# A change to a kernel

A Trainium2 kernel in Tile. Each change is traced through the code before it is run; then its result is given, and at the end why.

## The inputs

From the reference program:

~~~python
D_MODEL = 2048
BATCH = 1
SEQ = 256
DEPTH = 1
A_HEAD_DIM = 128
A_WIDTH = D_MODEL // 2
A_HEADS = A_WIDTH // A_HEAD_DIM
A_CHUNK = 64
B_HEAD_DIM = 128
B_WIDTH = D_MODEL // 2
B_HEADS = B_WIDTH // B_HEAD_DIM
Q_BLOCK = 128
D_FF = -(-(8 * D_MODEL) // (3 * 256)) * 256
N_IN = 4 * A_WIDTH + 3 * B_WIDTH + B_HEADS + 2 * D_MODEL
RMS_EPS = 1e-6
CHUNK = 64
N_META = 16
D_RWKV = 1024
RWKV_HEAD = 64
N_RWKV_HEADS = D_RWKV // RWKV_HEAD
D_DECAY_LORA = 64
D_AAA_LORA = 64
D_CONV = 1024
CONV_GROUP = 64
CONV_WIDTH = 3
LNX_EPS = 64e-5
RW_COLS = 4 * D_RWKV + D_DECAY_LORA + D_AAA_LORA
CV_COLS = 4 * D_CONV
IN_COLS = RW_COLS + CV_COLS
D_MIX = D_RWKV + D_CONV
_drawn_inputs = setup_inputs
def setup_inputs(seed=0):
    out = dict(first_inputs(seed))
    for name, value in second_inputs(seed + 1).items():
        if name != "x":
            out[name + "_2"] = value
    return out
def setup_inputs(seed=0):
    import zlib
    import numpy as np
    out = dict(_drawn_inputs(seed))
    spreads = {}
    factors = {'hgrn_norm_w': 4.455,
     'norm_mix_post': 2.983,
     'norm_ffn_pre': 3.057,
     'norm_ffn_post': 13.102,
     'w_lora_up_2': 5.448,
     'a0_2': 7.629,
     'k_k_2': 200.0,
     'k_a_2': 5.451,
     'lnx_g_2': 19.465,
     'lnx_b_2': 200.0,
     'b_fox_f': 5.033}
    for name, (base, spread) in spreads.items():
        noise = np.random.default_rng([zlib.crc32(name.encode()), seed]).standard_normal(out[name].shape)
        drawn = base * np.exp(spread * noise) if base else spread * noise
        out[name] = __import__('jax').numpy.asarray(drawn.astype(out[name].dtype))
    for name, factor in factors.items():
        out[name] = (out[name] * factor).astype(out[name].dtype)
    return out
~~~

## The kernel

This version passes the check below. Parts that the changes do not touch are left out, as marked.

~~~python
import math
from contextlib import ExitStack
import concourse.bass as bass
import concourse.tile as tile
from concourse import mybir
from concourse._compat import with_exitstack
from concourse.masks import make_identity
F32 = mybir.dt.float32
F32R = mybir.dt.float32r
U8 = mybir.dt.uint8
AF = mybir.ActivationFunctionType
ALU = mybir.AluOpType
AX = mybir.AxisListType
P = 128
D = 2048
S = 256
NM = 16
L = S + NM
KT = D // P
# ... lines 20 to 24 left out
WCH = 1024
# ... lines 26 to 29 left out
def bc_mid(ap, n):
    s = list(ap.shape)
    return ap.unsqueeze(1).to_broadcast([s[0], n] + s[1:])
# ... lines 33 to 41 left out
):
# ... lines 43 to 46 left out
    wpool = ctx.enter_context(tc.tile_pool(name="wpool", bufs=4))
    apool = ctx.enter_context(tc.tile_pool(name="apool", bufs=1))
    ps_acc = ctx.enter_context(tc.tile_pool(name="ps_acc", bufs=6, space=PSUM))
    ps_mix = ctx.enter_context(tc.tile_pool(name="ps_mix", bufs=2, space=PSUM))
    dram = ctx.enter_context(tc.tile_pool(name="dram", bufs=1, space=bass.MemoryType.DRAM))
# ... lines 52 to 79 left out
    mm_last = [None]
    def split(hi, lo, src, eng=dve):
        return (
            act.copy(hi, src),
            eng.tensor_tensor(lo, src, hi.bitcast(F32), ALU.subtract),
        )
# ... lines 86 to 90 left out
    hold = []
    pos = [0, 0]
    def plan_super(w2, c0, ncol, kts, ch=2):
        for k in range(0, len(kts), ch):
            plan.append((w2, kts[k], min(ch, len(kts) - k), c0, ncol))
# ... lines 96 to 98 left out
    def load_chunk():
        w2, k0, nk, c0, ncol = plan[pos[0]]
        pos[0] += 1
        st = wpool.tile([P, WCH], F32, name="st", bufs=3)
        n = nk * ncol
        nc.sync.dma_start(
            st[:, :n].rearrange("p (k n) -> p k n", n=ncol),
            w2[k0 * P:(k0 + nk) * P, c0:c0 + ncol].rearrange("(k p) n -> p k n", p=P),
        )
        loaded.append((st[:, :n], ncol))
    def issue_chunk():
# ... lines 110 to 112 left out
        wh, wl = (wpool.tile([P, WCH], F32R, name=name)[:, :st.shape[1]] for name in ("wh", "wl"))
        with ExitStack() as es:
            while hold:
                es.enter_context(tc.issue_after(hold.pop().ins))
            share = behind[0] is not None and queue and pos[0] % 3 == 0
            splits.append(split(wh, wl, st, pool if share else dve))
        ready.append(tuple(w.rearrange("p (k n) -> p k n", n=ncol) for w in (wh, wl)))
    def next_chunk(k0, c0, ncol):
        _, pk, nk, pc, pn = plan[pos[1]]
        assert (pk, pc, pn) == (k0, c0, ncol), (plan[pos[1]], k0, c0, ncol)
# ... lines 123 to 126 left out
    def feat_super(c0, ncol, nkt, hilo, n, evac):
        groups = [(m, min(P, ncol - m)) for m in range(0, ncol, P)]
        accs = [acc_bank() for _ in groups]
        k0 = 0
        while k0 < nkt:
            nk, (wh, wl) = next_chunk(k0, c0, ncol)
            ops = [hilo(k0 + k) for k in range(nk)]
# ... lines 134 to 145 stand in the diff
            pump(rate[0])
    def tok_super(c0, kts, hilo, evac, ncol=512):
        accs = [acc_bank()[:, :ncol] for _ in range(2)]
        nkt = len(kts)
        k0 = 0
        while k0 < nkt:
            nk, (wh, wl) = next_chunk(kts[k0], c0, ncol)
# ... lines 153 to 159 stand in the diff
                    pe.matmul(a, lo, wh[:, k, :], start=False, stop=False)
                    pe.matmul(a, hi, wl[:, k, :], start=False, stop=last)
            k0 += nk
            pump(rate[0])
        for tb, a in enumerate(accs):
            evac(tb, a)
    FC = 344
    OUT1_KT = list(range(8, KT)) + list(range(4))
    OUT2_KT = list(range(4, 8))
    ALL_KT = list(range(KT))
# ... lines 170 to 198 left out
    kpool = ctx.enter_context(tc.tile_pool(name="kpool", bufs=1, side="right"))
    mixers = ExitStack()
    cb1 = mixers.enter_context(tc.tile_pool(name="cb1", bufs=1, side="right"))
    tpool = mixers.enter_context(tc.tile_pool(name="tpool", bufs=1, side="right"))
    def T(i, dt=F32):
        t = tpool.tile([P, 2048], dt, name=f"t{i}")
# ... lines 205 to 210 stand in the diff
    prow = scr.tile([P, 2, P], F32, name="prow", tag="qe1", bufs=1)
    pcol = const.tile([P, 2, P], F32)
    pool.memset(prow, 0.0)
    rows = {}
    fill = [0, 0]
    def add_rows(key, ap, g):
        n = ap.shape[0]
        nc.gpsimd.dma_start(prow[fill[g]:fill[g] + n, g, :], ap)
        rows[key] = (g, fill[g])
# ... lines 220 to 222 left out
    def pv(key, i, n=1):
        g, o = rows[key]
        return pcol[:, g, o + i:o + i + n]
# ... lines 226 to 229 left out
    xt = [T(i) for i in (6, 7)]
    def load_x(c0, n):
        for tb in range(2):
            cs = slice(c0, c0 + n)
            nc.sync.dma_start(xt[tb][:, cs], x2d[tb * P:(tb + 1) * P, cs])
    pre_row = scr.tile([16, P], F32, name="pre_row", tag="qe0", bufs=1)
    nc.scalar.dma_start(pre_row, r128(norm_mix_pre[0]))
    add_rows("mix_post", r128(norm_mix_post[0]), 0)
    add_rows("ffn_pre", r128(norm_ffn_pre[0]), 0)
    add_rows("ffn_post", r128(norm_ffn_post[0]), 0)
    add_rows("in_g", r128(norm_in_g[0]), 0)
# ... lines 241 to 243 left out
    load_chunk()
    load_x(512, 512)
    load_chunk()
    load_x(1024, 1024)
    pre_col = cb1.tile([P, 16], F32)
# ... lines 249 to 256 stand in the diff
        for j in range(2):
            for tb in range(2):
                k = 2 * kp + j
                pe.transpose(
                    b[:, j * S + tb * P:j * S + (tb + 1) * P], xt[tb][:, k * P:(k + 1) * P], ident
                )
# ... lines 263 to 269 stand in the diff
        x_pair(kp)
        issue_chunk()
    x_pairs = [2]
    def h_ops0(k):
        while x_pairs[0] < min(KT // 2, k // 2 + 3):
            x_pair(x_pairs[0])
# ... lines 276 to 282 stand in the diff
    xT_dram = dram.tile([2, P, 8, S], F32, name="xT_dram")
    dg = cb1.tile([P, S], F32)
    dg_last = [None]
    def inv_norm(dst, src):
        q = act.activation(dst, src, AF.Sqrt, scale=1.0 / D, bias=eps_r)
        dve.reciprocal(dst, dst)
        return q
    def spread(r2):
        dg_last[0] = dve.tensor_tensor(
            dg.rearrange("p (b t) -> p b t", t=P), bc_mid(ident, 2), bc(r2, P), ALU.mult
# ... lines 293 to 297 left out
        for tb in range(2):
# ... lines 299 to 303 left out
    def row_scales():
        xsq = T(2)
        for tb in range(2):
            act.activation(xsq, xt[tb], AF.Square, accum_out=ssq[:, tb:tb + 1])
            yield
        inv_norm(rst, ssq)
        for _ in range(2):
            yield
        act.copy(rr1, spread(rst))
        while x_pairs[0] < KT // 2:
# ... lines 314 to 317 left out
    queue.append(row_scales())
# ... lines 319 to 345 left out
    def block_upper(lev):
        nb = P // lev
        bd = scr.tile([P, P], F32, name="bd", tag="z")
# ... lines 349 to 360 left out
    def level_masks():
        prev = block_upper(32)
        for li, lev in enumerate(LEVELS):
            bd = block_upper(lev)
            mt = scr.tile([P, P], F32, name="mt", tag="pt")
# ... lines 366 to 368 left out
            pool.tensor_tensor(mv, mv, iv, ALU.add)
            if lev == 1:
                pool.tensor_tensor(mt[:, P - 1:], mt[:, P - 1:], ident[:, P - 1:], ALU.add)
# ... lines 372 to 374 left out
    queue.append(level_masks())
# ... lines 376 to 381 left out
    def params():
# ... lines 383 to 385 left out
        dve.tensor_scalar(omu, pv("mu", 0, 33), -1.0, 1.0, ALU.mult, ALU.add)
        dve.tensor_scalar(oka, pv("k_a", 0, 8), -1.0, 1.0, ALU.mult, ALU.add)
        dve.tensor_tensor(lbt[:, 0, :], pv("lb0", 0, 8), pv("lb1", 0, 8), ALU.max)
        dve.tensor_tensor(lbt[:, 1, :], pv("lb0", 0, 8), lbt[:, 0, :], ALU.subtract)
        dve.tensor_tensor(lbt[:, 2, :], pv("lb1", 0, 8), lbt[:, 0, :], ALU.subtract)
        act.activation(lbt[:, 1:3, :], lbt[:, 1:3, :], AF.Exp)
        dve.tensor_tensor(lbt[:, 2, :], lbt[:, 1, :], lbt[:, 2, :], ALU.add)
        dve.reciprocal(lbt[:, 2, :], lbt[:, 2, :])
        dve.tensor_tensor(lbt[:, 3, :], lbt[:, 1, :], lbt[:, 2, :], ALU.mult)
        dve.tensor_scalar(lbt[:, 4, :], lbt[:, 3, :], -1.0, 1.0, ALU.mult, ALU.add)
        yield
    queue.append(params())
    def feat_section(c0, evac):
        for s in range(2):
            feat_super(c0 + 512 * s, 512, KT, h_ops0, S, lambda i, ps, s=s: evac(4 * s + i, ps))
    bk = T8(0)
    feat_section(5120, lambda j, ps: dve.tensor_tensor(bk[:, j, :], ps, rr1, ALU.mult))
    bq = T8(1)
    feat_section(4096, lambda j, ps: dve.tensor_tensor(bq[:, j, :], ps, rr1, ALU.mult))
    bv = T(2).rearrange("p (b n) -> p b n", n=1024)
    fz = cb1.tile([P, 5, 2, NH], F32)
    def ev_bv(s, tb, ps):
        n = min(FC, 1024 - FC * s)
        act.activation(bv[:, tb, FC * s:FC * s + n], ps[:, :n], AF.Copy, scale=rst[:, tb:tb + 1])
        if n < FC:
            act.activation(fz[:, 0, tb, :], ps[:, n:], AF.Copy, scale=rst[:, tb:tb + 1])
    for s in range(3):
        tok_super(
            6144 + FC * s, list(range(KT)), h_ops, lambda tb, ps, s=s: ev_bv(s, tb, ps), ncol=FC
        )
    crep = T8(8)
    ob = T8(9)
    oa = T8(10)
# ... lines 419 to 425 left out
    def fox():
        dve.tensor_tensor(fz[:, 0], fz[:, 0], bc_mid(bfox, 2), ALU.add)
        act.activation(fz[:, 1], fz[:, 0], AF.Abs)
        act.activation(fz[:, 2], fz[:, 1], AF.Exp, scale=-1.0)
# ... lines 430 to 434 left out
        for tb in range(2):
            pe.transpose(b[:NH, tb * P:(tb + 1) * P], fz[:, 4, tb, :], ident)
        fc = scr.tile([NH, 2, S], F32, name="fc", tag="qe0", bufs=1)
        dve.memset(fc[:, 0, :], 1.0)
        dve.tensor_tensor_scan(fc[:, 1, :], fc[:, 0, :], b[:NH, :S], 0.0, ALU.mult, ALU.add)
# ... lines 440 to 445 left out
        def scores(hd):
            b = banks[hd] = mix_bank()
            pe.matmul(b[:, 0:P], bq[:, hd, 0:P], bk[:, hd, 0:P], start=True, stop=True)
            pe.matmul(b[:, P:3 * P], bq[:, hd, P:S], bk[:, hd, :], start=True, stop=True)
        def maxima(hd):
            b = banks.pop(hd)
            lg = lgs[hd] = scr.tile([P, 3 * P], F32, name="lg", tag="lg")
# ... lines 453 to 455 left out
            dve.tensor_tensor(lgd, lgd, bc_mid(cmask, 2), ALU.add)
            st8 = sts[hd] = scr.tile([P, 8], F32, name="st8")
# ... lines 458 to 469 left out
        def turn(hd):
# ... lines 471 to 474 left out
            pt = pts[hd] = scr.tile([P, 3 * P], F32, name="pt", tag="pt")
            act.copy(pt, b[:, :3 * P])
        def values(hd):
# ... lines 478 to 481 left out
            act.copy(ob[:, hd, :], b[:, :S])
        yield from pipeline([scores, maxima, normalise, turn, values], NH)
    queue.append(fox())
    ka = T8(3)
    ba = T8(4)
    def ev_af(j, ps):
        sgn = scr.tile([P, S], F32, name="sgn", tag="pt")
        z = scr.tile([P, S], F32, name="z")
        dve.tensor_tensor(z, ps, rr1, ALU.mult)
        act.activation(ka[:, j, :], z, AF.Sigmoid, scale=-1.0)
        act.activation(sgn, z, AF.Sigmoid)
        pool.tensor_scalar(ka[:, j, :], ka[:, j, :], lbt[:, 4, j:j + 1], None, ALU.mult)
        pool.tensor_scalar(ba[:, j, :], sgn, lbt[:, 4, j:j + 1], lbt[:, 3, j:j + 1], ALU.mult, ALU.add)
    feat_section(1024, ev_af)
    def log_decay():
        for j in range(0, NH, 2):
            with tc.issue_after(exp_last[0].ins):
                act.activation(ba[:, j:j + 2, :], ba[:, j:j + 2, :], AF.Ln)
            yield
            for i in range(4):
                sl = ba[:, j + i // 2, (i % 2) * P:(i % 2 + 1) * P]
                dve.tensor_tensor_scan(sl, ones, sl, 0.0, ALU.mult, ALU.add)
    queue.append(log_decay())
    aq = T8(5)
    feat_section(0, lambda j, ps: dve.tensor_tensor(aq[:, j, :], ps, rr1, ALU.mult))
    va = T(6).rearrange("p (b n) -> p b n", n=1024)
    ga_s = T8(7)
    hgrn_last = [None]
    def hgrn():
        qes = [scr.tile([P, 4, S], F32, name=f"qe{i}", bufs=1) for i in range(2)]
        kes = [scr.tile([P, 4, S], F32, name=f"ke{i}", bufs=1) for i in range(2)]
        sc8 = T(8)
        scs = sc8[:, :1024].rearrange("p (b h n) -> p b h n", b=2, h=4)
# ... lines 515 to 518 left out
        for g in range(2):
            hs = slice(4 * g, 4 * g + 4)
            bsc = None
            for lev in [128, 64, 32] + LEVELS:
# ... lines 523 to 526 left out
                bb, qq, kk = v(ba[:, hs, :]), v(aq[:, hs, :]), v(ka[:, hs, :])
# ... lines 528 to 530 left out
                lo = slice(0, lev)
                hi = slice(lev, 2 * lev) if lev == 128 else slice(lev - 1, 2 * lev)
                if lev == 128:
                    act.activation(q2[:, :, hi], bb[:, :, hi], AF.Exp)
                else:
                    pool.tensor_tensor(
                        q2[:, :, hi], bb[:, :, hi], anc.to_broadcast([P, nb, lev + 1]), ALU.subtract
                    )
                    act.activation(q2[:, :, hi], q2[:, :, hi], AF.Exp)
                pool.tensor_tensor(k2[:, :, lo], anc.to_broadcast([P, nb, lev]), bb[:, :, lo], ALU.subtract)
                act.activation(k2[:, :, lo], k2[:, :, lo], AF.Exp)
                dve.tensor_tensor(q2[:, :, hi], q2[:, :, hi], qq[:, :, hi], ALU.mult)
                dve.tensor_tensor(k2[:, :, lo], k2[:, :, lo], kk[:, :, lo], ALU.mult)
                yield
                if lev == 128:
# ... lines 546 to 548 left out
                    act.copy(scx, b.rearrange("p (h n) -> p h n", n=P))
                    yield
                    continue
                if lev >= 32:
                    for tb in range(2):
                        b = mix_bank()
                        b4 = b.rearrange("p (h n) -> p h n", n=P)
                        for n0 in range(0, P, 2 * lev):
# ... lines 557 to 563 left out
                            act.copy(scs[r, tb, :, c], b4[r, :, c])
# ... lines 565 to 567 left out
                for tb in range(2):
# ... lines 569 to 572 left out
                    dve.copy_predicated(
                        scs[:, tb], bc_mid(lmask[:, li, :], 4), b.rearrange("p (h n) -> p h n", n=P)
                    )
                yield
            dk = scr.tile([P, 2, 4], F32, name="dk")
            dve.tensor_tensor(
                dk.rearrange("p b h -> p h b"), aq[:, hs, P - 1::P], ka[:, hs, P - 1::P], ALU.mult
# ... lines 580 to 582 left out
            dve.tensor_tensor(
                scs[:, :, :, P - 1], scs[:, :, :, P - 1], b[:, :8].rearrange("p (b h) -> p b h", h=4), ALU.add
            )
            yield
            for tb in range(2):
# ... lines 588 to 595 left out
                st8 = scr.tile([P, 12], F32, name="hst")
                on = scr.tile([P, 4, P], F32, name="on", tag="lg")
                for h in range(4):
                    act.activation(on[:, h, :], b[:, h * P:(h + 1) * P], AF.Square, accum_out=st8[:, h:h + 1])
                hgrn_last[0] = act.activation(st8[:, 4:8], st8[:, 0:4], AF.Sqrt, scale=1.0 / P, bias=eps_r)
# ... lines 601 to 607 left out
                dve.scalar_tensor_tensor(
                    oa[:, hs, ts], b2.rearrange("p (h n) -> p h n", n=P), pv("hnw", 0),
# ... lines 610 to 612 left out
    queue.append(hgrn())
    for s in range(2):
        tok_super(
            2048 + 512 * s, list(range(KT)), h_ops,
            lambda tb, ps, s=s: act.activation(
                va[:, tb, 512 * s:512 * s + 512], ps, AF.Copy, scale=rst[:, tb:tb + 1]
            ),
        )
    def ev_ag(j, ps):
        z = scr.tile([P, S], F32, name="z")
        dve.tensor_tensor(z, ps, rr1, ALU.mult)
        act.activation(ga_s[:, j, :], z, AF.Sigmoid)
        pool.tensor_tensor(ga_s[:, j, :], ga_s[:, j, :], z, ALU.mult)
    feat_section(3072, ev_ag)
    def gate_tiles(i0, i1, c0):
        t = [T8(i0), T8(i1)]
        for s in range(4):
            feat_super(
                c0 + 512 * s, 512, KT, h_ops, S,
                lambda i, ps, s=s: dve.tensor_tensor(t[s // 2][:, (4 * s + i) % 8, :], ps, rr1, ALU.mult),
            )
        return t
# ... lines 635 to 644 stand in the diff
            with tc.issue_after(hgrn_last[0].ins):
                act.activation(gb_t[1][:, ks, :], gb_t[1][:, ks, :], AF.Sigmoid)
            yield
    drain()
    queue.append(pre_b())
    ga_t = gate_tiles(2, 8, 7176)
    drain()
    def ev_up(tiles, j, ps):
        t = tiles[j // 8][:, j % 8, :]
        dve.tensor_tensor(t, t, ps, ALU.mult)
# ... lines 655 to 678 stand in the diff
    def ev_merge(j, ps):
# ... lines 680 to 688 stand in the diff
        def tile_of(tiles, j, n=1):
            return tiles[j // 8][:, j % 8:j % 8 + n, :]
        def products(j):
            y, r = tile_of(y_tiles, j)[:, 0], tile_of(res, j)[:, 0]
            t = acc2 if j == 0 else scr.tile([P, 2, S], F32, name="sq2", bufs=2)
            dve.tensor_tensor(t[:, 1, :], y, r, ALU.mult)
            act.activation(t[:, 0, :], y, AF.Square)
            if j > 0:
                pool.tensor_tensor(acc2, acc2, t, ALU.add)
        def sums(t, first, final):
            for tb in range(2):
                pe.matmul(
                    last[tb][:, 0:1], t[:, tb * P:(tb + 1) * P], ones[:, 0:1], start=first, stop=final
                )
        def ev(j, ps):
            sq = acc if j == 0 else scr.tile([P, S], F32, name="sq", bufs=4)
            q = act.activation(sq, ps, AF.Square)
            if j == 0:
                with tc.issue_after(q.ins):
                    act.preload_act_table(AF.Sqrt)
            if j >= KT - 4:
                if not late:
                    last.extend((mix_bank(), mix_bank()))
                    sums(acc, True, False)
                else:
                    sums(late[-1][2], False, False)
                late.append((j, ps, sq))
                return
            act.activation(tile_of(y_tiles, j)[:, 0], ps, AF.Copy, scale=pv(wkey, j))
            queue.append(gather(j, sq))
        def gather(j, sq):
            products(j)
            if j > 0:
                pool.tensor_tensor(acc, acc, sq, ALU.add)
            yield
        rows = {}
        def finish():
            sums(late[-1][2], False, True)
            for tb in range(2):
                q = act.activation(
                    rt[:, tb:tb + 1], last[tb][:, 0:1], AF.Sqrt, scale=1.0 / D, bias=eps_r
                )
            dve.reciprocal(rt, rt)
            rows["ps"] = spread(rt)
            hold[:] = [q, dg_last[0]]
            for j, ps, _ in late:
                dve.tensor_scalar(tile_of(y_tiles, j)[:, 0], ps, pv(wkey, j), None, ALU.mult)
            rows["sb"] = scr.tile([P, S], F32, name="rr", bufs=1)
            queue.append(next_scale())
        def merge(k0, n, eng, row):
            y, r = tile_of(y_tiles, k0, n), tile_of(res, k0, n)
            dve.tensor_tensor(y, y, bc_mid(row, n), ALU.mult)
# ... lines 741 to 747 stand in the diff
        def ops(k):
            while done[0] < min(KT, k + 6 - k % 2):
                k0 = done[0]
                if k0 == 0:
                    merge(0, 1, dve, rows["ps"])
                    merge(1, 1, dve, rows["ps"])
                    act.copy(rows["sb"], rows["ps"])
                else:
                    merge(k0, 2, dve if k0 < 4 else pool, rows["sb"])
                    if k0 == 4:
# ... lines 758 to 764 stand in the diff
                for i in range(2):
                    token_sums(b[:, 2 * i:2 * i + 2], [acc2[:, i, :]])
            dve.tensor_tensor(sxx_out, rt, b[:, 0:2], ALU.mult)
            dve.scalar_tensor_tensor(sxx_out, b[:, 2:4], 2.0, sxx_out, ALU.mult, ALU.add)
            dve.tensor_tensor(sxx_out, sxx_out, rt, ALU.mult)
            dve.tensor_tensor(sxx_out, sxx_out, sxx_in, ALU.add)
            inv_norm(rt, sxx_out)
            yield
            act.copy(rnext, spread(rt))
            yield
        return ev, finish, ops, done
    rr2 = cb1.tile([P, S], F32, name="rr2", tag="rr1")
    ssq1 = cb1.tile([P, 2], F32)
    ssq2 = cb1.tile([P, 2], F32)
# ... lines 779 to 789 stand in the diff
    for s in range(DFF // 512):
        sg = scr.tile([P, 4, S], F32, name="sg", tag="sg", bufs=1)
        def ev_gate(i, ps):
            dve.tensor_tensor(sg[:, i, :], ps, rr2, ALU.mult)
            act.activation(sg[:, i, :], sg[:, i, :], AF.Silu)
            pool.tensor_tensor(sg[:, i, :], sg[:, i, :], rr2, ALU.mult)
        def ev_hid(i, ps):
            j = 4 * s + i
            dve.tensor_tensor(hid[j // 8][:, j % 8, :], sg[:, i, :], ps, ALU.mult)
        feat_super(512 * s, 512, KT, f_ops, S, ev_gate)
        feat_super(DFF + 512 * s, 512, KT, f_ops, S, ev_hid)
    hq = []
    hpos = [0, 0]
    HN = DFF // P // 2
    def hid_ops(k):
# ... lines 805 to 824 stand in the diff
    nc.scalar.dma_start(mrow, meta_tokens)
    for q in range(2):
        b = mix_bank()
        for k in range(8):
            pe.transpose(b[:, k * NM:(k + 1) * NM], mrow[:, (8 * q + k) * P:(8 * q + k + 1) * P], ident[:NM, :NM])
        act.copy(mcol[:, 8 * q:8 * q + 8, :], b[:, :8 * NM].rearrange("p (k t) -> p k t", t=NM))
    msqt = msc[:, 1, :].rearrange("p (k t) -> p k t", t=NM)
    act.activation(msqt, mcol, AF.Square)
    mred = msc[:, 2, :NM]
    dve.tensor_reduce(mred, msqt.rearrange("p k t -> p t k"), AX.X, ALU.add)
    bm = mix_bank()
# ... lines 836 to 848 stand in the diff
            z = rw.tile([P, L], F32, name="z", bufs=2)
        dve.tensor_tensor(z[:, :n], ps, rr3[:, t0:], ALU.mult)
        om, mu = omu[:, mi:mi + 1], pv("mu", mi)
        if t0 == 0:
            act.activation(dst, z, AF.Copy, scale=om)
            dve.scalar_tensor_tensor(dst[:, 1:], z[:, :L - 1], mu, dst[:, 1:], ALU.mult, ALU.add)
        else:
            o = NM - t0
            act.activation(dst, z[:, o:n], AF.Copy, scale=om)
            dve.scalar_tensor_tensor(dst, z[:, o - 1:n - 1], mu, dst, ALU.mult, ALU.add)
    T14 = NM - 2
    def sec(c0, t0, evac):
        feat_super(c0, 512, KT, x_ops(t0), L - t0, evac)
    def k_proj(hf, ops, z):
        kT = kpool.tile([P, 4, L], F32, name="k")
        feat_super(1024 + 512 * hf, 512, KT, ops, L,
# ... lines 865 to 867 left out
    def turn_residual():
        for hf in range(2):
            while merged[0] < 8 * hf + 8:
                yield 2.0
            for tb in range(2):
                xs = T(3 + tb)[:, 1024 * hf:1024 * hf + 1024].rearrange("p (q n) -> p q n", q=2)
                for q in range(2):
# ... lines 875 to 879 left out
                    act.copy(xs[:, q, :], b)
                    yield
                nc.scalar.dma_start(x2_dram[tb, hf], xs.rearrange("p q n -> p (q n)"))
    queue.append(turn_residual())
    lt = kpool.tile([P, L], F32, name="lt")
    z_scr = lambda: scr.tile([P, L], F32, name="z", tag="sq2", bufs=2)
# ... lines 886 to 888 left out
    kT = k_proj(0, x_ops0, z_scr)
    drain()
    feat_super(4096, P, KT, x_ops(0), L, ev_lora)
# ... lines 892 to 894 left out
    mixpool = b2stack.enter_context(tc.tile_pool(name="mixpool", bufs=1, side="right"))
    mixt = mixpool.tile([P, KT, S], F32, name="mixt")
    rwstack = ExitStack()
    rw = rwstack.enter_context(tc.tile_pool(name="rw", bufs=1, side="right"))
    def r4(name, n=L, tag=""):
        t = rw.tile([P, 4, L], F32, name=name, tag=tag or name)
        return t[:, :, :n]
    def conv_half(hf):
        u = rw.tile([P, 4, S + 2], F32, name="u")
        n = S + 2
        def ev_c(i, ps):
            dve.tensor_tensor(u[:, i, :], ps, rr3[:, T14:], ALU.mult)
        def ev_h(i, ps):
            z = rw.tile([P, L], F32, name="z", bufs=2)
            f = 4 * hf + i
            o = mixt[:, 8 + f, :]
            dve.tensor_tensor(z[:, :n], ps, rr3[:, T14:], ALU.mult)
            dve.tensor_tensor(u[:, i, :], u[:, i, :], z[:, :n], ALU.mult)
            act.activation(o, u[:, i, 2:], AF.Copy, scale=pv("conv2", f))
            dve.scalar_tensor_tensor(o, u[:, i, 1:n - 1], pv("conv1", f), o, ALU.mult, ALU.add)
            dve.scalar_tensor_tensor(o, u[:, i, 0:n - 2], pv("conv0", f), o, ALU.mult, ALU.add)
        def ev_g(i, ps):
            z = rw.tile([P, L], F32, name="z", bufs=2)
            g = rw.tile([P, S], F32, name="g", bufs=2)
            o = mixt[:, 8 + 4 * hf + i, :]
            dve.tensor_tensor(z[:, :S], ps, rr3[:, NM:], ALU.mult)
            act.activation(g, z[:, :S], AF.Sigmoid)
            pool.tensor_tensor(g, g, z[:, :S], ALU.mult)
            pool.tensor_tensor(o, o, g, ALU.mult)
        def ev_b(i, ps):
            g = rw.tile([P, S], F32, name="g", bufs=2)
            o = mixt[:, 8 + 4 * hf + i, :]
            dve.tensor_tensor(g, ps, rr3[:, NM:], ALU.mult)
            pool.tensor_tensor(o, o, g, ALU.mult)
        base = 4224 + 512 * hf
        sec(base + 1024, T14, ev_c)
        sec(base + 2048, T14, ev_h)
        sec(base + 3072, NM, ev_g)
        sec(base, NM, ev_b)
    def r_proj(hf):
        rT = r4("r", S)
        sec(512 * hf, T14, lambda i, ps: ev_shift(rT[:, i, :], 4 * hf + i, ps, T14))
        return rT
    def v_proj(hf):
        vf = rw.tile([P, 48 + 4 * L], F32, name="v")
        pool.memset(vf[:, 0:48], 0.0)
        vT = vf[:, 48:].rearrange("p (a t) -> p a t", t=L)
        sec(2048 + 512 * hf, 0, lambda i, ps: ev_shift(vT[:, i, :], 16 + 4 * hf + i, ps, 0))
        return vT, vf
    def g_proj(hf):
        def ev(i, ps):
            g = rw.tile([P, S], F32, name="g", bufs=2)
            f = 4 * hf + i
            ev_shift(mixt[:, f, :], 24 + f, ps, T14)
            act.activation(g, mixt[:, f, :], AF.Sigmoid)
            pool.tensor_tensor(mixt[:, f, :], mixt[:, f, :], g, ALU.mult)
        sec(3072 + 512 * hf, T14, ev)
    def c64(t, pi):
        return t.rearrange("p a (c t) -> p a c t", t=64)[:, :, pi::2, :]
    def rwkv(hf, kT, src):
# ... lines 955 to 962 left out
        for j in range(4):
            f = f0 + j
            b = mix_bank()
            pe.matmul(b[:, :L], wlu[0:64, f * P:(f + 1) * P], lt[0:64, :], start=True, stop=True)
            act.activation(sw[:, j, :], b[:, :L], AF.Sigmoid, bias=wa0[:, f:f + 1])
            b = mix_bank()
            pe.matmul(b[:, :L], wlu[64:P, f * P:(f + 1) * P], lt[64:P, :], start=True, stop=True)
            act.activation(aa[:, j, :], b[:, :L], AF.Sigmoid, bias=wa0[:, 8 + f:9 + f])
# ... lines 971 to 973 left out
        for j in range(4):
            act.activation(tmp[:, j, :], kT[:, j, :], AF.Square, scale=pv("k_k", f0 + j))
        for j in range(4):
            dve.tensor_tensor_scan(sw[:, j, :], rmask, sw[:, j, :], 0.0, ALU.mult, ALU.add)
        yield 1.4
        for j in range(4):
            b = mix_bank()
            pe.matmul(b[:, :L], bd64, tmp[:, j, :], start=True, stop=True)
            dve.tensor_scalar(tmp[:, j, :], b[:, :L], 1e-24, None, ALU.max)
# ... lines 983 to 985 left out
        act.activation(tmp, tmp, AF.Exp, scale=-0.5)
        yield 0.6
        ein = r4("ein")
        act.activation(ein, sw, AF.Exp, scale=-EMH)
        for j in range(4):
            dve.scalar_tensor_tensor(kk[:, j, :], kT[:, j, :], pv("k_k", f0 + j), tmp[:, j, :], ALU.mult, ALU.mult)
        yield 1.7
        act.activation(sw, sw, AF.Exp, scale=EMH)
        eneg = sw
        for j in range(4):
            f = f0 + j
            dve.tensor_scalar(tmp[:, j, :], aa[:, j, :], pv("k_a", f), oka[:, f:f + 1], ALU.mult, ALU.add)
# ... lines 998 to 1002 left out
        km, em, nm_ = kk[:, :, NM:], ein[:, :, NM:], eneg[:, :, NM:]
        dve.tensor_tensor(ARm[:, :, 1:NM], kk[:, :, 1:NM], ein[:, :, 0:NM - 1], ALU.mult)
# ... lines 1005 to 1009 left out
        while "v" not in src:
            yield 9.0
        rT = src["r"]
# ... lines 1013 to 1210 left out
        def group_norm(cp):
# ... lines 1212 to 1236 left out
            mo = mixt[:, f0:f0 + 4, ts]
# ... lines 1238 to 1240 left out
        for c in range(4):
# ... lines 1242 to 1255 left out
            R = rw.tile([P, 4, P], F32, name="R", tag="s2", bufs=2)
            act.activation(R[ra], b3[ra], AF.Copy, scale=-1.0)
# ... lines 1258 to 1270 left out
            act.copy(UV[ra, pi, :, cp, :], b23[ra])
# ... lines 1272 to 1274 left out
            if c < 3:
# ... lines 1276 to 1280 left out
                for h in range(2):
                    q = slice(64 * h, 64 * h + 64)
                    dve.tensor_tensor(Z[q, :, q], Zd[q, :, q], b4[q, :, q], ALU.add)
# ... lines 1284 to 1290 left out
            act.copy(Y[ro, cp], b3[ro])
            yield
        for _ in norm0:
# ... lines 1294 to 1302 left out
    rmask = rw.tile([P, L], F32, name="rmask")
    pool.memset(rmask, 1.0)
    pool.memset(rmask[:, 0:1], 0.0)
    pool.memset(rmask[:, NM:].rearrange("p (c t) -> p c t", t=64)[:, :, 0:1], 0.0)
# ... lines 1307 to 1314 left out
    for h in range(2):
        q = slice(64 * h, 64 * h + 64)
        for pi in range(2):
            ia, ir = 64 * pi, 64 * (1 - pi)
            dve.tensor_copy(mk[q, pi, ia:ia + 64], up_f[q, q])
            dve.tensor_tensor(mk[q, pi, ir:ir + 64], up_f[q, q], ident[q, q], ALU.add)
# ... lines 1321 to 1329 left out
    for hf in range(2):
# ... lines 1331 to 1333 left out
        src = {}
        queue.append(rwkv(hf, kT, src))
        src["r"] = r_proj(hf)
        src["v"] = v_proj(hf)
        if hf == 0:
# ... lines 1339 to 1360 stand in the diff
    def x_cols(tb, s):
        return xt2[2 * tb + s // 2][:, 2 * (s % 2):2 * (s % 2) + 2, :].rearrange("p a t -> p (a t)")
    def ev_part(s, tb, ps):
        if s == 0 and tb == 0:
            for i in range(4):
                nc.scalar.dma_start(xt2[i].rearrange("p a t -> p (a t)"), x2_dram[i // 2, i % 2])
        dve.tensor_tensor(x_cols(tb, s), x_cols(tb, s), ps, ALU.add)
# ... lines 1368 to 1374 stand in the diff
    def ev_out(s, tb, ps):
        xs = x_cols(tb, s)
        dve.tensor_tensor(xs, xs, ps, ALU.add)
        sqj = rw.tile([P, 512], F32, name="sqj", tag="s2", bufs=2)
        act.activation(sqj, xs, AF.Square, accum_out=fs[:, tb, s:s + 1])
        if s < 2 + tb:
            pool.tensor_tensor(xs, xs, gfr[:, 512 * s:512 * s + 512], ALU.mult)
    def finish_rows(tb):
        dve.tensor_reduce(fs[:, tb, 4:5], fs[:, tb, 0:4], AX.X, ALU.add)
        act.activation(fs[:, tb, 5:6], fs[:, tb, 4:5], AF.Sqrt, scale=1.0 / D, bias=eps_r)
        dve.reciprocal(fs[:, tb, 6:7], fs[:, tb, 5:6])
        rs = fs[:, tb, 6:7]
        for s in (0, 3, 1, 2):
# ... lines 1388 to 1390 left out
            elif s == 1:
                act.activation(xs, xs, AF.Copy, scale=rs)
# ... lines 1393 to 1399 left out
    for s in range(2):
        tok_super(512 * s, OUT2_KT, mix_ops, lambda tb, ps, s=s: ev_out(s, tb, ps))
    chunks = {}
    for tb in range(2):
        for s in range(2, 4):
            a = acc_bank()
            for k in OUT2_KT:
# ... lines 1407 to 1413 stand in the diff
            ev_out(s, tb, a)
        finish_rows(tb)
    rwstack.close()
    b2stack.close()
_INS = [
# ... lines 1419 to 1424 left out
_OUT_SHAPE = (1, S, D)
def kernel(**inputs):
# ... lines 1427 to 1431 left out
    for name in _INS:
        a = _np.ascontiguousarray(inputs[name])
        arrays[f"in_{name}_dram"] = a
        args.append(
            nc.dram_tensor(f"in_{name}_dram", a.shape, mybir.dt.from_np(a.dtype), kind="ExternalInput").ap()
        )
    args.append(nc.dram_tensor("out_0_dram", _OUT_SHAPE, F32, kind="ExternalOutput").ap())
# ... lines 1439 to 1442 left out
~~~

## The check

Each version is built for the chip and then run in the instruction-level simulator with its race detector on. The run must end, and the outputs must be finite and agree with the reference within bounds. A version can fail by a data race, a semaphore race, a deadlock, NaN or inf, wrong values, a read of memory that it has not written, or a refusal by the build. The simulator fills memory that was never written with NaN and refuses most reads of bytes that still belong to an earlier tile. Tile gives a tile its slot at its first write; tiles of one tag take their slots in the order in which the code first writes them, while other ready work may be reordered; a deadlock over slots is found when the kernel is built.

## Change 1, to the kernel above

~~~diff
--- before.py
+++ after.py
@@ -134,12 +134,17 @@
             for i, ((m, mw), a) in enumerate(zip(groups, accs)):
                 av = a[:mw, :n]
                 for k in range(nk):
-                    hi, lo = ops[k]
+                    pair = ops[k]
                     first = k0 + k == 0
                     last = k0 + k == nkt - 1
-                    pe.matmul(av, wh[:, k, m:m + mw], hi, start=first, stop=False)
-                    pe.matmul(av, wh[:, k, m:m + mw], lo, start=False, stop=False)
-                    mm_last[0] = pe.matmul(av, wl[:, k, m:m + mw], hi, start=False, stop=last)
+                    pe.matmul(av, wl[:, k, m:m + mw], pair[:, 0, :], start=first, stop=False)
+                    if 2 * n <= 512:
+                        mm_last[0] = pe.matmul(
+                            bc_mid(av, 2), wh[:, k, m:m + mw], pair, start=False, stop=last
+                        )
+                    else:
+                        pe.matmul(av, wh[:, k, m:m + mw], pair[:, 0, :], start=False, stop=False)
+                        mm_last[0] = pe.matmul(av, wh[:, k, m:m + mw], pair[:, 1, :], start=False, stop=last)
                 if k0 + nk == nkt:
                     evac(i, av)
             k0 += nk
@@ -153,7 +158,7 @@
             ops = [hilo(kts[k0 + k]) for k in range(nk)]
             for tb, a in enumerate(accs):
                 for k in range(nk):
-                    hi, lo = (t[:, tb * P:(tb + 1) * P] for t in ops[k])
+                    hi, lo = (ops[k][:, i, tb * P:(tb + 1) * P] for i in range(2))
                     first = k0 + k == 0
                     last = k0 + k == nkt - 1
                     pe.matmul(a, hi, wh[:, k, :], start=first, stop=False)
@@ -205,6 +210,8 @@
         return t
     def T8(i, dt=F32):
         return T(i, dt).rearrange("p (k t) -> p k t", t=S)
+    def T4(i):
+        return T(i, F32R).rearrange("p (k a t) -> p k a t", a=2, t=S)
     scr_stack = ExitStack()
     scr = scr_stack.enter_context(tc.tile_pool(name="scr", bufs=2, side="right"))
     x2d = x[0]
@@ -249,8 +256,12 @@
     b = mix_bank()
     pe.transpose(b[:, :16], pre_row, ident[:16, :16])
     hold.append(dve.tensor_copy(pre_col, b[:, :16]))
-    ah = apool.tile([P, KT, S], F32R, name="ah")
-    al = apool.tile([P, KT, S], F32R, name="al")
+    def operand(n=S):
+        t = apool.tile([P, KT, 2, n], F32R, name="opnd")
+        return t
+    def split_pair(t, src):
+        return split(t[:, :, 0, :], t[:, :, 1, :], src)
+    ah = operand()
     xT_sb = [T8(0), T8(1)]
     def x_pair(kp):
         b = mix_bank()
@@ -263,7 +274,7 @@
         bv = b.rearrange("p (k t) -> p k t", t=S)
         h = scr.tile([P, 2, S], F32, name="hq", tag="lg")
         dve.tensor_tensor(h, bv, bc(pre_col[:, 2 * kp:2 * kp + 2], S), ALU.mult)
-        hold[:] = split(ah[:, 2 * kp:2 * kp + 2, :], al[:, 2 * kp:2 * kp + 2, :], h)
+        hold[:] = split_pair(ah[:, 2 * kp:2 * kp + 2], h)
         act.copy(xT_sb[kp // 4][:, 2 * (kp % 4):2 * (kp % 4) + 2, :], bv)
     issue_chunk()
     for kp in range(2):
@@ -276,7 +287,7 @@
             x_pairs[0] += 1
         return h_ops(k)
     def h_ops(k):
-        return ah[:, k, :], al[:, k, :]
+        return ah[:, k]
     ssq = cb1.tile([P, 2], F32)
     rst = cb1.tile([P, 2], F32)
     rr1 = cb1.tile([P, S], F32, name="rr1")
@@ -635,10 +646,10 @@
     gb_t = gate_tiles(0, 1, 9224)
     up = {}
     def pre_b():
-        up["b"] = T8(3, F32R), T8(5, F32R)
+        up["b"] = [T4(3), T4(5)]
         for q in range(4):
             ks = slice(2 * q, 2 * q + 2)
-            split(up["b"][0][:, ks, :], up["b"][1][:, ks, :], ob[:, ks, :])
+            split_pair(up["b"][q // 2][:, 2 * (q % 2):2 * (q % 2) + 2], ob[:, ks, :])
             with tc.issue_after(hgrn_last[0].ins):
                 act.activation(gb_t[0][:, ks, :], gb_t[0][:, ks, :], AF.Sigmoid)
             yield
@@ -655,24 +666,24 @@
     def pre_a():
         for q in range(4):
             ks = slice(2 * q, 2 * q + 2)
-            split(up["a"][0][:, ks, :], up["a"][1][:, ks, :], oa[:, ks, :])
+            split_pair(up["a"][q // 2][:, 2 * (q % 2):2 * (q % 2) + 2], oa[:, ks, :])
             act.activation(ga_t[0][:, ks, :], ga_t[0][:, ks, :], AF.Sigmoid)
             yield
             act.activation(ga_t[1][:, ks, :], ga_t[1][:, ks, :], AF.Sigmoid)
             yield
     def up_section(key, evac):
-        hi, lo = up[key]
+        t = up[key]
         for s in range(4):
-            feat_super(512 * s, 512, 8, lambda k: (hi[:, k, :], lo[:, k, :]), S,
+            feat_super(512 * s, 512, 8, lambda k: t[k // 4][:, k % 4], S,
                        lambda i, ps, s=s: evac(4 * s + i, ps))
-    up["a"] = tuple(apool.tile([P, KT, S], F32R, name=n)[:, 0:8, :] for n in ("ah", "al"))
+    up_a = operand()
+    up["a"] = [up_a[:, 0:4], up_a[:, 4:8]]
     queue.append(pre_a())
     up_section("b", lambda j, ps: ev_up(gb_t, j, ps))
     drain()
     scr_stack.close()
     scr = scr_stack.enter_context(tc.tile_pool(name="scr2", bufs=2, side="right"))
-    mh = [T8(3, F32R), T8(4, F32R)]
-    ml = [T8(5, F32R), T8(6, F32R)]
+    mg = [T4(i) for i in (3, 4, 5, 6)]
     res = [T8(7), T8(9)]
     for i in range(2):
         nc.scalar.dma_start(res[i], xT_dram[i])
@@ -680,9 +691,9 @@
         t = ga_t[j // 8][:, j % 8, :]
         dve.tensor_tensor(t, t, ps, ALU.mult)
         pool.tensor_tensor(t, t, gb_t[j // 8][:, j % 8, :], ALU.add)
-        split(mh[j // 8][:, j % 8, :], ml[j // 8][:, j % 8, :], t)
+        split_pair(mg[j // 4][:, j % 4:j % 4 + 1], t.unsqueeze(1))
     up_section("a", ev_merge)
-    def boundary(y_tiles, wkey, nkey, sxx_in, hi, lo, col0, rnext, sxx_out):
+    def boundary(y_tiles, wkey, nkey, sxx_in, opnd, col0, rnext, sxx_out):
         acc = scr.tile([P, S], F32, name="sacc", bufs=1)
         last = []
         late = []
@@ -741,7 +752,7 @@
             eng.tensor_tensor(r, r, y, ALU.add)
             for i in range(n):
                 w = pv(nkey, k0 + i)
-                h, l_ = hi[:, k0 + i, col0:col0 + S], lo[:, k0 + i, col0:col0 + S]
+                h, l_ = (opnd[:, k0 + i, a, col0:col0 + S] for a in range(2))
                 act.activation(h, r[:, i, :], AF.Copy, scale=w)
                 dve.scalar_tensor_tensor(l_, r[:, i, :], w, h.bitcast(F32), ALU.mult, ALU.subtract)
         done = [0]
@@ -758,7 +769,7 @@
                         for j in range(KT - 4, KT):
                             products(j)
                 done[0] += 2
-            return hi[:, k, :], lo[:, k, :]
+            return opnd[:, k]
         def next_scale():
             b = mix_bank()
             with tc.issue_after(mm_last[0].ins):
@@ -779,11 +790,10 @@
     rt = cb1.tile([P, 2], F32)
     acc2 = cb1.tile([P, 2, S], F32)
     yt = [T8(0), T8(1)]
-    fh = apool.tile([P, KT, S], F32R, name="ah")
-    fl = apool.tile([P, KT, S], F32R, name="al")
-    ev, fin, f_ops, _ = boundary(yt, "mix_post", "ffn_pre", ssq, fh, fl, 0, rr2, ssq1)
+    fo = operand()
+    ev, fin, f_ops, _ = boundary(yt, "mix_post", "ffn_pre", ssq, fo, 0, rr2, ssq1)
     for s in range(4):
-        feat_super(512 * s, 512, KT, lambda k: (mh[k // 8][:, k % 8, :], ml[k // 8][:, k % 8, :]), S,
+        feat_super(512 * s, 512, KT, lambda k: mg[k // 4][:, k % 4], S,
                    lambda i, ps, s=s: ev(4 * s + i, ps))
     fin()
     hid = [T8(i) for i in (3, 4, 5, 6, 8, 10)]
@@ -805,20 +815,17 @@
         if k % 2 == 0:
             while hpos[0] < min(4 * HN, hpos[1] + 3):
                 c = hpos[0] % HN
-                hh = scr.tile([P, 2, S], F32R, name="hh", bufs=3)
-                hl = scr.tile([P, 2, S], F32R, name="hl", bufs=3)
-                split(hh, hl, hid[c // 4][:, 2 * (c % 4):2 * (c % 4) + 2, :])
-                hq.append((hh, hl))
+                hh = scr.tile([P, 2, 2, S], F32R, name="hh", bufs=3)
+                split_pair(hh, hid[c // 4][:, 2 * (c % 4):2 * (c % 4) + 2, :])
+                hq.append(hh)
                 hpos[0] += 1
             hpos[1] += 1
             hq[:] = hq[-3:] if len(hq) > 3 else hq
-        hh, hl = hq[max(0, len(hq) - 1 - (hpos[0] - hpos[1]))]
-        return hh[:, k % 2, :], hl[:, k % 2, :]
-    ah2 = apool.tile([P, KT, L], F32R, name="ah")
-    al2 = apool.tile([P, KT, L], F32R, name="al")
+        return hq[max(0, len(hq) - 1 - (hpos[0] - hpos[1]))][:, k % 2]
+    xo = operand(L)
     rr3 = const.tile([P, L], F32)
     yt = [T8(0), T8(1)]
-    ev, fin, x_ops0, merged = boundary(yt, "ffn_post", "in_g", ssq1, ah2, al2, NM, rr3[:, NM:], ssq2)
+    ev, fin, x_ops0, merged = boundary(yt, "ffn_post", "in_g", ssq1, xo, NM, rr3[:, NM:], ssq2)
     mrow = T(2)[:NM, :]
     msc = scr.tile([P, 4, S], F32, name="msc", tag="sg", bufs=1)
     mcol = msc[:, 0, :].rearrange("p (k t) -> p k t", t=NM)
@@ -836,13 +843,13 @@
     pe.matmul(bm[:, :NM], ones, mred, start=True, stop=True)
     inv_norm(rr3[:, :NM], bm[:, :NM])
     dve.tensor_tensor(mcol, mcol, bc(pv("in_g", 0, KT), NM), ALU.mult)
-    split(ah2[:, :, :NM], al2[:, :, :NM], mcol)
+    split_pair(xo[:, :, :, :NM], mcol)
     for s in range(4):
         feat_super(512 * s, 512, DFF // P, hid_ops, S,
                    lambda i, ps, s=s: ev(4 * s + i, ps))
     fin()
     def x_ops(t0):
-        return lambda k: (ah2[:, k, t0:], al2[:, k, t0:])
+        return lambda k: xo[:, k, :, t0:]
     def ev_shift(dst, mi, ps, t0, z=None):
         n = L - t0
         if z is None:
@@ -1339,22 +1346,21 @@
             g_proj(0)
             g_proj(1)
         conv_half(hf)
-    xh = apool.tile([P, KT, S], F32R, name="ah")
-    xl = apool.tile([P, KT, S], F32R, name="al")
+    mo = operand()
     x0 = rw.tile([P, 2, 2, S], F32R, name="x0", tag="wlu")
-    split(x0[:, 0], x0[:, 1], mixt[:, 8:10, :])
+    split_pair(x0, mixt[:, 8:10, :])
     cut = []
     def mix_ops(k):
         if k in (8, 9):
-            ops = x0[:, 0, k - 8, :], x0[:, 1, k - 8, :]
+            ops = x0[:, k - 8]
         else:
-            ops = xh[:, k, :], xl[:, k, :]
+            ops = mo[:, k]
         if k not in OUT1_KT:
             return ops
         while len(cut) < min(12, OUT1_KT.index(k) // 2 * 2 + 6):
             j = OUT1_KT[len(cut)]
             if j != 8:
-                split(xh[:, j:j + 2, :], xl[:, j:j + 2, :], mixt[:, j:j + 2, :])
+                split_pair(mo[:, j:j + 2], mixt[:, j:j + 2, :])
             cut.extend((j, j + 1))
         return ops
     xt2 = [mixt[:, 8:12, :], mixt[:, 12:16, :], mixt[:, 0:4, :], rw.tile([P, 4, S], F32, name="x3", tag="u")]
@@ -1368,7 +1374,7 @@
     for s in range(4):
         tok_super(512 * s, OUT1_KT, mix_ops, lambda tb, ps, s=s: ev_part(s, tb, ps))
     drain()
-    split(xh[:, 4:8, :], xl[:, 4:8, :], mixt[:, 4:8, :])
+    split_pair(mo[:, 4:8], mixt[:, 4:8, :])
     gfr = rw.tile([P, D], F32, name="gfr", tag="AR")
     nc.gpsimd.dma_start(gfr, norm_f_g.partition_broadcast(P))
     fs = rw.tile([P, 2, 8], F32, name="fs")
@@ -1407,7 +1413,7 @@
                 if k % 2 == 0 and tb == 0:
                     chunks[s, k] = next_chunk(k, 512 * s, 512)[1]
                 wh, wl = (w[:, k % 2, :] for w in chunks[s, k - k % 2])
-                hi, lo = (t[:, tb * P:(tb + 1) * P] for t in mix_ops(k))
+                hi, lo = (mix_ops(k)[:, i, tb * P:(tb + 1) * P] for i in range(2))
                 pe.matmul(a, hi, wh, start=k == OUT2_KT[0], stop=False)
                 pe.matmul(a, lo, wh, start=False, stop=False)
                 pe.matmul(a, hi, wl, start=False, stop=k == OUT2_KT[-1])
~~~

### Trace

1. The hunks in the diff's order.
   - `feat_super`: operands become one `pair` [P, 2, n]. The `wl` product goes first with `start=first`. For `2 * n <= 512`, one matmul writes `bc_mid(av, 2)`; otherwise there are two.
   - `tok_super`: hi and lo are sliced from `ops[k][:, i, ...]`.
   - `T4(i)`: a view of T(i) as [P, 4, 2, 256].
   - `operand`, `split_pair`: one tag "opnd" replaces "ah" and "al".
   - `x_pair`, `h_ops`: write and read `ah[:, k]`.
   - `pre_b`: slots t3 and t5 as `T4`, split by q.
   - `pre_a`, `up_section`, `up_a`, `mg`: k//4 and k%4 indexing; `mg` on t3 to t6.
   - `ev_merge`, `boundary`: writes through `mg` and `opnd`.
   - `fo`, `xo`, `hid_ops`, `x_ops`: new layouts, with `hh` now [P, 2, 2, S].
   - `mo`, `x0`, `mix_ops` and the last loop: the same for the out projection.

2. Space. "ah" and "al" each peaked at 16 × 272 × 4 = 17408 bytes, together 34816. "opnd" peaks at 16 × 2 × 272 × 4 = 34816. `hh` and `hl` took 3 × 2 × 2048 = 12288; the new `hh` takes 3 × 4096 = 12288. `x0` keeps its shape. `T4` covers 4 × 2 × 256 = 2048 elements, exactly one T slot. The totals do not change.

3. Does merging two tags into one with `bufs=1` create a slot cycle? The order of tiles is `ah`, `up_a`, `fo`, `xo`, `mo`.
   - `up_a` is first written in `pre_a`, queued after `drain()` and after both `gate_tiles` calls have traced their reads of `ah`.
   - `fo` is first written in `merge`, called from `f_ops` after `fin()`. By then `up_section("a")` has been traced.
   - `xo` is first written by `split_pair(xo[:, :, :, :NM], mcol)`, after the `f_ops` loops.
   - `mo` is written after `conv_half(1)`, the last reader of `xo`.
   - Each new first write follows the last traced read of its predecessor, and none of those reads needs the successor, so no cycle forms.

4. `x_pair` at kp=0 writes `ah[:, 0:2]`: hi into [:, 0:2, 0, :], lo into [:, 0:2, 1, :]. The source `h` is [P, 2, S], so the shapes agree. kp=7 writes k 14 and 15. `h_ops0(k)` advances to k//2+3 pairs before returning `ah[:, k]`: k=0 has 3 pairs and k=15 has all 8. `split_pair` returns the tuple from `split`, which `hold[:] =` accepts. Every read is preceded by its write.

5. `pre_b`: q=0 writes `up["b"][0][:, 0:2]` from `ob[:, 0:2]`; q=1 writes [0][:, 2:4]; q=2 and q=3 write [1]. `up_section` reads `t[k // 4][:, k % 4]`: k=0 is [0][:,0], k=5 is [1][:,1], k=7 is [1][:,3]. `up["a"]` uses `up_a[:, 0:4]` and `up_a[:, 4:8]` with the same index. Producers and consumers match.

6. `mg[j // 4][:, j % 4:j % 4 + 1]` is [P, 1, 2, S]; `split_pair` makes [P, 1, S] views and the source is `t.unsqueeze(1)`, also [P, 1, S]. j runs 0 to 15 over four tiles, and the mix projection reads k//4, k%4. Slots t3 and t5 held `up["b"]`, whose readers come before `ev_merge`; `hid` takes t3 to t6 after the mix projection is traced. This closes.

7. `boundary` writes `opnd[:, k0 + i, a, col0:col0 + S]`. For `xo`, col0 is 16, so columns 16 to 271 are filled per a, and the meta split fills 0 to 15 for all k and both halves. `x_ops(t0)` reads `xo[:, k, :, t0:]`, fully written. The views interleave hi and lo in one tile, but they are disjoint bytes and Tile orders overlapping accesses.

8. `hid_ops`: `hq.append(hh)` and the unchanged index return [P, 2, S] after `[:, k % 2]`. Three live entries match `bufs=3`. `mix_ops`: k=8 gives `x0[:, 0]`, k=9 gives `x0[:, 1]`; k=4 to 7 read `mo[:, 4:8]`, split after `drain()`. The token slices are [P, 128], legal stationary operands as before.

9. Which widths reach the folded matmul? n=256 gives 512 and takes it. n=272 (t0=0) gives 544 and n=258 (T14) gives 516; both go to the else branch. With t0=NM, n is 256 and the pair steps 272 elements between halves, an ordinary free-dimension step. The moving operand is at most 128×512, the limit the Trainium skill's tensor-engine page gives. Partitions come from dim 0 in every operand.

10. Is the repeated output sound? `bc_mid(av, 2)` is [mw, 2, 256] with a zero step in the middle, so column t is named at output positions t and 256+t. The footprint is 1 KiB inside one bank; the output count is 512, within one matmul's limit.

11. Take k=0, m=0. `pe.matmul(av, wl..., pair[:, 0, :], start=first, ...)` clears the bits of that bank, writes wl·hi and sets bits on all 256 columns. The pair matmul has `start=False`: position t finds its bit set and adds wh·hi, and position 256+t finds it set and adds wh·lo. A middle k, say 7, adds to set bits everywhere. The last k does the same with `stop=last`, which does not alter the arithmetic. The sum wl·hi + wh·hi + wh·lo equals the old sum, reordered in fp32.

12. Could the second visit read an old value and lose the first addition? The PSUM page of the Trainium skill describes accumulation as adding the current output element to the destination element, and results arrive one column per cycle; the two visits are 256 columns apart. By that rule both land. The skill's warning about an element named twice concerns a DMA destination, not TensorE. It does not state a result for a zero output step. A model that gathers all 512 old values before storing would keep only wh·lo and give wrong values, so this stays the open risk.

13. Could the added start reorder harm a neighbour group? Each `a` comes from its own `acc_bank()`, so a clear touches one accumulator only. `evac(i, av)` follows the last matmul, and `mm_last` still names the last one issued.

14. Weighing. Layout, space, slots and first writes all close. The riskiest access is the zero-step `bc_mid(av, 2)` output; it closes by `start=first` having moved to the `wl` matmul, so every folded visit accumulates onto a set bit. The forecast is a pass, with wrong values as the leading alternative and a build refusal of the repeated output behind it.

Verdict before the run: it passes the check (chance of passing: 64 in 100).

### Result

The version was refused by the build.

~~~text
AssertionError: Matmult output 0 (acc_191): the access pattern [[512, 128], [0, 2], [1, 256]] ([step, count] pairs, steps in elements) names some elements more than once. No semaphore wait can go between two writes of one instruction, and bass does not define which of them stays (an accumulating DMA loses additions). Name each element once, or split the instruction into several, each waiting for the one before to complete.
  line 1446, in kernel: fused_two_blocks(tc, *args)
  line 413, in fused_two_blocks: feat_section(5120, lambda j, ps: dve.tensor_tensor(bk[:, j, :], ps, rr1, ALU.mult))
  line 411, in feat_section: feat_super(c0 + 512 * s, 512, KT, h_ops0, S, lambda i, ps, s=s: evac(4 * s + i, ps))
  line 142, in feat_super: mm_last[0] = pe.matmul(
~~~

## Why change 1 failed

Another version passed the same check. Against the failing version (the hunks that bear on the fault; 12 others are left out):

~~~diff
--- before.py
+++ after.py
@@ -132,23 +132,31 @@
             nk, (wh, wl) = next_chunk(k0, c0, ncol)
             ops = [hilo(k0 + k) for k in range(nk)]
             for i, ((m, mw), a) in enumerate(zip(groups, accs)):
-                av = a[:mw, :n]
+                wide = 2 * n <= 512
+                av = a[:mw, :2 * n].rearrange("p (a t) -> p a t", a=2) if wide else a[:mw, :n]
                 for k in range(nk):
                     pair = ops[k]
                     first = k0 + k == 0
                     last = k0 + k == nkt - 1
-                    pe.matmul(av, wl[:, k, m:m + mw], pair[:, 0, :], start=first, stop=False)
-                    if 2 * n <= 512:
+                    if wide:
+                        pe.matmul(av, wh[:, k, m:m + mw], pair, start=first, stop=False)
                         mm_last[0] = pe.matmul(
-                            bc_mid(av, 2), wh[:, k, m:m + mw], pair, start=False, stop=last
+                            av[:, 1, :], wl[:, k, m:m + mw], pair[:, 0, :], start=False, stop=last
                         )
                     else:
-                        pe.matmul(av, wh[:, k, m:m + mw], pair[:, 0, :], start=False, stop=False)
-                        mm_last[0] = pe.matmul(av, wh[:, k, m:m + mw], pair[:, 1, :], start=False, stop=last)
+                        pe.matmul(av, wh[:, k, m:m + mw], pair[:, 0, :], start=first, stop=False)
+                        pe.matmul(av, wh[:, k, m:m + mw], pair[:, 1, :], start=False, stop=False)
+                        mm_last[0] = pe.matmul(av, wl[:, k, m:m + mw], pair[:, 0, :], start=False, stop=last)
                 if k0 + nk == nkt:
                     evac(i, av)
             k0 += nk
             pump(rate[0])
+    def total(dst, ps):
+        act.copy(dst, ps[:, 1, :])
+        return dve.tensor_tensor(dst, ps[:, 0, :], dst, ALU.add)
+    def scaled(dst, ps, row):
+        total(dst, ps)
+        dve.tensor_tensor(dst, dst, row, ALU.mult)
     def tok_super(c0, kts, hilo, evac, ncol=512):
         accs = [acc_bank()[:, :ncol] for _ in range(2)]
         nkt = len(kts)
~~~

The refused line is the folded matmul in `feat_super`, `bc_mid(av, 2), wh[:, k, m:m + mw], pair, start=False, stop=last`. `bc_mid` unsqueezes dim 1 and broadcasts it, so `av` of [128, 256] becomes the output pattern `[[512, 128], [0, 2], [1, 256]]`. Its 2 × 256 = 512 positions per partition name only 256 elements, each twice: wh·hi and wh·lo fall on the same column within one instruction.

The deciding rule comes from the message: an output must name each element once, because no semaphore wait can go between two writes of one instruction and bass does not define which of them stays. The first caller is `feat_section(5120, ...)` with n = S = 256, where `2 * n <= 512` holds, so the build stops there.

Hunk 1 of the repair cures it. `av` becomes `a[:mw, :2 * n].rearrange("p (a t) -> p a t", a=2)`, with 512 distinct columns. wh·hi lands in half 0 and wh·lo in half 1. The wl·hi product is added to half 1 by a separate matmul, and `total` adds the halves. The kernel before the change kept hi and lo in separate matmuls, each naming its 256 columns once.

On a chip. The build refuses this version, so no program exists and nothing reaches a chip.

The trace in hindsight. Step 10 is where the trace turned wrong. It wrote that "column t is named at output positions t and 256+t", which is the refused pattern, but then checked only the bank footprint and the 512-column limit. Step 11 went on to treat the two visits as two ordered accumulations, and step 12 supported that with the 256-column spacing. Step 12 also set aside the warning about an element named twice because the page states it for a DMA destination. That is the page's wording, but the reason given there, that no wait can go between two writes of one transfer, applies as much to one matmul.

Step 14 ranked a build refusal last and called the access closed because `start=first` had moved. Moving it makes the accumulate bits right; it does nothing to the zero step. The broadcast in `bc_mid`, used as an output, showed the fault before the run. The recount of steps 2 and 9 (17408 bytes, 544 and 516) holds.

To carry over. When a change passes a broadcast view as an instruction's output, count distinct elements against positions: a zero step with a count above 1 names elements twice, and the build refused such a matmul output even with accumulation intended.
